# Reworked final normalisation and output tail of the fused layer, with a finer slot wait for weight splitting

A Trainium2 kernel in raw Bass, reviewed for correctness before it was run.

## The reference

~~~python
import jax, jax.numpy as jnp
from jax import lax
import numpy as np
D_MODEL = 2048
BATCH = 1
SEQ = 256
DEPTH = 1
N_MEM = 256
MLA_HEADS = 16
QK_NOPE_DIM = 128
QK_ROPE_DIM = 64
V_HEAD_DIM = 128
KV_LORA_RANK = 512
QK_HEAD_DIM = QK_NOPE_DIM + QK_ROPE_DIM
SOFTMAX_SCALE = QK_HEAD_DIM ** -0.5
ROPE_THETA = 10000.0
Q_BLOCK = 128
LRU_WIDTH = D_MODEL
LRU_BLOCKS = 16
LRU_BLOCK_DIM = LRU_WIDTH // LRU_BLOCKS
LRU_CONV_WIDTH = 4
LRU_C = 8.0
X_HEADS = 4
X_HEAD_DIM = 128
D_FF = 5632
FFN_CONV_WIDTH = 3
EPS = 1e-6
Q_COLS = MLA_HEADS * QK_HEAD_DIM
IN_SIZES = (Q_COLS, KV_LORA_RANK, QK_ROPE_DIM, LRU_WIDTH, LRU_WIDTH, D_MODEL, D_MODEL)
IN_COLS = sum(IN_SIZES)
IN_SPLIT_IDX = tuple(int(v) for v in np.cumsum(IN_SIZES)[:-1])
kernel_name = "hybrid_mla_rglru_gated_merge_layer"
def rmsnorm(x, g):
    x32 = x.astype(jnp.float32)
    y = x32 * lax.rsqrt(jnp.mean(x32 * x32, axis=-1, keepdims=True) + EPS)
    return (y * g.astype(jnp.float32)).astype(x.dtype)
def rope_tables(positions):
    inv_freq = ROPE_THETA ** (-jnp.arange(0, QK_ROPE_DIM, 2, dtype=jnp.float32) / QK_ROPE_DIM)
    ang = positions.astype(jnp.float32)[..., None] * inv_freq
    return jnp.cos(ang), jnp.sin(ang)
def apply_rope(x, cos, sin):
    x32 = x.astype(jnp.float32)
    x1, x2 = jnp.split(x32, 2, axis=-1)
    out = jnp.concatenate([x1 * cos - x2 * sin, x2 * cos + x1 * sin], axis=-1)
    return out.astype(x.dtype)
def causal_dwconv(x, w, b):
    k_width = w.shape[0]
    s = x.shape[1]
    xp = jnp.pad(x, ((0, 0), (k_width - 1, 0), (0, 0)))
    acc = b
    for k in range(k_width):
        acc = acc + xp[:, k:k + s] * w[k]
    return acc
def mla_attention(q_in, ckv, k_rope, positions, g_ckv, w_ukv):
    b, s, _ = q_in.shape
    cos, sin = rope_tables(positions)
    q = q_in.reshape(b, s, MLA_HEADS, QK_HEAD_DIM)
    q_nope, q_rope = q[..., :QK_NOPE_DIM], q[..., QK_NOPE_DIM:]
    q_rope = apply_rope(q_rope, cos[:, :, None], sin[:, :, None])
    q = jnp.concatenate([q_nope, q_rope], axis=-1)
    k_rope = apply_rope(k_rope, cos, sin)
    kv = (rmsnorm(ckv, g_ckv) @ w_ukv).reshape(b, s, MLA_HEADS, QK_NOPE_DIM + V_HEAD_DIM)
    k_nope, v = kv[..., :QK_NOPE_DIM], kv[..., QK_NOPE_DIM:]
    k = jnp.concatenate([k_nope, jnp.broadcast_to(k_rope[:, :, None], (b, s, MLA_HEADS, QK_ROPE_DIM))], axis=-1)
    n_blocks = s // Q_BLOCK
    q_blocks = q.reshape(b, n_blocks, Q_BLOCK, MLA_HEADS, QK_HEAD_DIM).transpose(1, 0, 2, 3, 4)
    starts = jnp.arange(n_blocks, dtype=jnp.int32) * Q_BLOCK
    k_idx = jnp.arange(s, dtype=jnp.int32)
    def one_block(args):
        qb, start = args
        sc = jnp.einsum('bqhd,bkhd->bhqk', qb, k).astype(jnp.float32) * SOFTMAX_SCALE
        q_idx = start + jnp.arange(Q_BLOCK, dtype=jnp.int32)
        mask = q_idx[:, None] >= k_idx[None, :]
        p = jax.nn.softmax(jnp.where(mask, sc, -jnp.inf), axis=-1)
        return jnp.einsum('bhqk,bkhd->bqhd', p.astype(v.dtype), v)
    o = lax.map(one_block, (q_blocks, starts))
    return o.transpose(1, 0, 2, 3, 4).reshape(b, s, MLA_HEADS * V_HEAD_DIM)
def rg_lru(x, w_rg, b_rg, w_ig, b_ig, lam):
    b, s, w = x.shape
    xh = x.reshape(b, s, LRU_BLOCKS, LRU_BLOCK_DIM)
    r = jax.nn.sigmoid(jnp.einsum('bshi,hij->bshj', xh, w_rg) + b_rg).reshape(b, s, w)
    i = jax.nn.sigmoid(jnp.einsum('bshi,hij->bshj', xh, w_ig) + b_ig).reshape(b, s, w)
    log_a = -LRU_C * r.astype(jnp.float32) * jax.nn.softplus(-lam.astype(jnp.float32))
    a = jnp.exp(log_a)
    u = jnp.sqrt(-jnp.expm1(2.0 * log_a)) * (i * x).astype(jnp.float32)
    def combine(left, right):
        a1, b1 = left
        a2, b2 = right
        return a1 * a2, a2 * b1 + b2
    _, h = lax.associative_scan(combine, (a, u), axis=1)
    return h.astype(x.dtype)
def setup_inputs(seed: int = 0) -> dict:
    key = jax.random.key(seed)
    ks = jax.random.split(key, 32)
    f32 = jnp.float32
    def nrm(k, shape, fan_in):
        return jax.random.normal(k, shape, f32) * (fan_in ** -0.5)
    def gain(k, shape):
        return 1.0 + 0.05 * jax.random.normal(k, shape, f32)
    def bias(k, shape):
        return 0.01 * jax.random.normal(k, shape, f32)
    L = DEPTH
    x = jax.random.normal(ks[0], (BATCH, SEQ, D_MODEL), f32)
    mem = jax.random.normal(ks[1], (BATCH, N_MEM, D_MODEL), f32)
    offset = jax.random.randint(ks[2], (BATCH, 1), 0, 1024, dtype=jnp.int32)
    positions = offset + jnp.arange(SEQ, dtype=jnp.int32)[None, :]
    a0 = jax.random.uniform(ks[3], (L, LRU_WIDTH), f32, 0.9, 0.999)
    sig = a0 ** (1.0 / LRU_C)
    lru_lambda = jnp.log(sig) - jnp.log1p(-sig)
    return {
        "x": x,
        "mem": mem,
        "positions": positions,
        "g_pre_mix": gain(ks[4], (L, D_MODEL)),
        "g_post_mix": gain(ks[5], (L, D_MODEL)),
        "w_in": nrm(ks[6], (L, D_MODEL, IN_COLS), D_MODEL),
        "g_ckv": gain(ks[7], (L, KV_LORA_RANK)),
        "w_ukv": nrm(ks[8], (L, KV_LORA_RANK, MLA_HEADS * (QK_NOPE_DIM + V_HEAD_DIM)), KV_LORA_RANK),
        "w_o_mla": nrm(ks[9], (L, MLA_HEADS * V_HEAD_DIM, D_MODEL), MLA_HEADS * V_HEAD_DIM),
        "w_conv_lru": nrm(ks[10], (L, LRU_CONV_WIDTH, LRU_WIDTH), LRU_CONV_WIDTH),
        "b_conv_lru": bias(ks[11], (L, LRU_WIDTH)),
        "w_rg": nrm(ks[12], (L, LRU_BLOCKS, LRU_BLOCK_DIM, LRU_BLOCK_DIM), LRU_BLOCK_DIM),
        "b_rg": bias(ks[13], (L, LRU_BLOCKS, LRU_BLOCK_DIM)),
        "w_ig": nrm(ks[14], (L, LRU_BLOCKS, LRU_BLOCK_DIM, LRU_BLOCK_DIM), LRU_BLOCK_DIM),
        "b_ig": bias(ks[15], (L, LRU_BLOCKS, LRU_BLOCK_DIM)),
        "lru_lambda": lru_lambda,
        "w_o_lru": nrm(ks[16], (L, LRU_WIDTH, D_MODEL), LRU_WIDTH),
        "w_out": nrm(ks[17], (L, D_MODEL, D_MODEL), D_MODEL),
        "g_pre_x": gain(ks[18], (L, D_MODEL)),
        "g_post_x": gain(ks[19], (L, D_MODEL)),
        "g_mem": gain(ks[20], (L, D_MODEL)),
        "w_cq": nrm(ks[21], (L, D_MODEL, X_HEADS * X_HEAD_DIM), D_MODEL),
        "w_ck": nrm(ks[22], (L, D_MODEL, X_HEADS * X_HEAD_DIM), D_MODEL),
        "w_cv": nrm(ks[23], (L, D_MODEL, X_HEADS * X_HEAD_DIM), D_MODEL),
        "w_co": nrm(ks[24], (L, X_HEADS * X_HEAD_DIM, D_MODEL), X_HEADS * X_HEAD_DIM),
        "g_pre_ffn": gain(ks[25], (L, D_MODEL)),
        "g_post_ffn": gain(ks[26], (L, D_MODEL)),
        "w_up": nrm(ks[27], (L, D_MODEL, 2 * D_FF), D_MODEL),
        "w_fconv": nrm(ks[28], (L, FFN_CONV_WIDTH, 2 * D_FF), FFN_CONV_WIDTH),
        "b_fconv": bias(ks[29], (L, 2 * D_FF)),
        "w_down": nrm(ks[30], (L, D_FF, D_MODEL), D_FF),
    }
def reference(x, mem, positions, g_pre_mix, g_post_mix, w_in, g_ckv, w_ukv, w_o_mla,
              w_conv_lru, b_conv_lru, w_rg, b_rg, w_ig, b_ig, lru_lambda, w_o_lru, w_out,
              g_pre_x, g_post_x, g_mem, w_cq, w_ck, w_cv, w_co,
              g_pre_ffn, g_post_ffn, w_up, w_fconv, b_fconv, w_down):
    b, s, _ = x.shape
    m = mem.shape[1]
    for l in range(DEPTH):
        h = rmsnorm(x, g_pre_mix[l])
        proj = h @ w_in[l]
        q_in, ckv, k_rope, lru_x, lru_y, gate_mla, gate_lru = jnp.split(proj, IN_SPLIT_IDX, axis=-1)
        o_mla = mla_attention(q_in, ckv, k_rope, positions, g_ckv[l], w_ukv[l]) @ w_o_mla[l]
        xc = causal_dwconv(lru_x, w_conv_lru[l], b_conv_lru[l])
        hr = rg_lru(xc, w_rg[l], b_rg[l], w_ig[l], b_ig[l], lru_lambda[l])
        o_lru = (hr * jax.nn.gelu(lru_y, approximate=True)) @ w_o_lru[l]
        merged = jax.nn.sigmoid(gate_mla) * o_mla + jax.nn.sigmoid(gate_lru) * o_lru
        x = x + rmsnorm(merged @ w_out[l], g_post_mix[l])
        h = rmsnorm(x, g_pre_x[l])
        mn = rmsnorm(mem, g_mem[l])
        cq = (h @ w_cq[l]).reshape(b, s, X_HEADS, X_HEAD_DIM)
        ck = (mn @ w_ck[l]).reshape(b, m, X_HEADS, X_HEAD_DIM)
        cv = (mn @ w_cv[l]).reshape(b, m, X_HEADS, X_HEAD_DIM)
        sc = jnp.einsum('bshd,bmhd->bhsm', cq, ck).astype(jnp.float32) * (X_HEAD_DIM ** -0.5)
        p = jax.nn.softmax(sc, axis=-1).astype(cv.dtype)
        co = jnp.einsum('bhsm,bmhd->bshd', p, cv).reshape(b, s, X_HEADS * X_HEAD_DIM)
        x = x + rmsnorm(co @ w_co[l], g_post_x[l])
        h = rmsnorm(x, g_pre_ffn[l])
        up = causal_dwconv(h @ w_up[l], w_fconv[l], b_fconv[l])
        gate, val = jnp.split(up, 2, axis=-1)
        x = x + rmsnorm((jax.nn.gelu(gate, approximate=True) * val) @ w_down[l], g_post_ffn[l])
    return x
_drawn_inputs = setup_inputs
def setup_inputs(seed=0):
    import zlib
    import numpy as np
    out = dict(_drawn_inputs(seed))
    spreads = {}
    factors = {'b_rg': 36.962, 'b_ig': 8.0, 'b_fconv': 8.0}
    for name, (base, spread) in spreads.items():
        noise = np.random.default_rng([zlib.crc32(name.encode()), seed]).standard_normal(out[name].shape)
        drawn = base * np.exp(spread * noise) if base else spread * noise
        out[name] = __import__('jax').numpy.asarray(drawn.astype(out[name].dtype))
    for name, factor in factors.items():
        out[name] = (out[name] * factor).astype(out[name].dtype)
    return out
~~~

## The kernel before

This version passed the check below.

Parts that the change does not touch are left out, as marked.

~~~python
from contextlib import ExitStack
import concourse.bass as bass
from concourse import mybir
F32 = mybir.dt.float32
F32R = mybir.dt.float32r
I32 = mybir.dt.int32
ALU = mybir.AluOpType
ACT = mybir.ActivationFunctionType
AX = mybir.AxisListType.X
P = 128
D = 2048
T = 256
KT = D // P
HEADS, NOPE, ROPE = 16, 128, 64
QH = NOPE + ROPE
RANK = 512
RT = RANK // P
XH = 4
DFF = 5632
FT = DFF // P
GROUPS = [(0, 16), (16, 16), (32, 12)]
EPS = 1e-6
SLOTS = 4
LEAD = 2
OFF_CKV = HEADS * QH
OFF_LX = OFF_CKV + RANK + ROPE
OFF_LY = OFF_LX + D
OFF_GM = OFF_LY + D
OFF_GL = OFF_GM + D
X_GROUPS = [(0, 1), (1, 1), (2, 2), (4, 2), (6, 2), (8, 4), (12, 4)]
X_GROUP = [n for n, (_, count) in enumerate(X_GROUPS) for _ in range(count)]
CKV_BANKS = [3, 7]
H_PAIRS = [(0, 1), (0, 6), (1, 0), (1, 1), (1, 2), (1, 4), (1, 5), (1, 6)]
# ... lines 34 to 36 left out
TWO_PI = (6.28125, 0.0019350051879882812, 3.019916050561733e-07)
MAGIC = 12582912.0
PI = 3.141592653589793
SCALE = QH ** -0.5
TERMS = [(0, 0), (1, 0), (0, 1)]
XSCALE = 128 ** -0.5
Q_ORDER = [1, 2, 0]
NEG = -1e30
G_PRE_MIX, G_POST_MIX, G_PRE_X, G_POST_X, G_MEM, G_PRE_FFN, G_POST_FFN, B_CONV = range(0, 128, 16)
W_CONV, B_RG, B_IG, LAM, G_CKV = 128, 192, 208, 224, 240
W_F, B_F = 256, 640
# ... lines 48 to 75 left out
class Tally:
    def __init__(self, eng, sem):
        self.eng, self.sem, self.n, self.off = eng, sem, 0, 0
    def mark(self, ins):
        ins.then_inc(self.sem, 1)
        self.n += 1
        return ins
    def now(self):
        return self.off + self.n
    def wait(self):
        self.eng.wait_ge(self.sem, self.now())
    def link(self, ins):
        self.mark(ins)
        self.wait()
PH_A = Phase(None, 1, [0] * 7 + [1])
PH_Q0 = Phase(PH_A, 1, [0, 0, 0, 3])
PH_UKV = Phase(PH_Q0, 2, [4] * 4)
PH_Q = Phase(PH_UKV, HEADS // 2 - 1, [0, 0, 0, 3])
PH_GM = Phase(PH_Q, 2, [0, 0, 0, 2] * 2, crosses=False)
PH_OM = Phase(PH_GM, 2, [0, 0, 0, 2] * 2, crosses=False)
PH_LRU = Phase(PH_OM, 8, [0, 2, 0, 2])
PH_OL = Phase(PH_LRU, 4, [0, 0, 0, 2] * 2, crosses=False)
PH_WO = Phase(PH_OL, 4, [0] * 4)
PH_CK = Phase(PH_WO, 1, [0, 2, 0, 2])
PH_CQ = Phase(PH_CK, 1, [0, 2, 0, 2])
PH_CV = Phase(PH_CQ, 1, [0, 2, 0, 2])
PH_CO = Phase(PH_CV, 1, [0] * 4)
# ... lines 103 to 107 left out
PIECES = _last.p_end
def build(nc, a, out):
# ... lines 110 to 120 left out
    with ExitStack() as ctx:
        def sb(name, shape, dt=F32):
            return ctx.enter_context(nc.sbuf_tensor(name, shape, dt))
        def sem(name):
            return ctx.enter_context(nc.semaphore(name))
        raw = sb("raw", [P, SLOTS, 2048])
        wsp = sb("wsp", [P, SLOTS, 2, 2048], F32R)
        hsp = sb("hsp", [P, KT, 2 * T], F32R)
        asp = sb("asp", [P, KT, 2 * T], F32R)
        big_a = sb("big_a", [P, KT, T])
        big_b = sb("big_b", [P, KT, T])
        scr = sb("scr", [P, 4096])
        cr = sb("cr", [P, 4, T])
        par = sb("par", [P, 6 * P])
        ident = sb("ident", [P, P])
        ones = sb("ones", [P, P])
        mask = sb("mask", [P, 3 * P])
        pos_i = sb("pos_i", [P, T + 1], I32)
        cur = sb("cur", [P, 512])
        st = sb("st", [P, 96])
        nst = sb("nst", [P, 4, 20])
        ps = ctx.enter_context(nc.psum_tensor("ps", [P, 8, 512], F32))
        def s(c, n=1):
            return scr[:, c * T:(c + n) * T]
        a_tok = big_a[:, :, :].rearrange("p (m k) t -> p m (k t)", m=2)
        b_tok = big_b[:, :, :].rearrange("p (m k) t -> p m (k t)", m=2)
        out_sb = raw[:, 0:2, :]
        x3_tok, y_tok = a_tok, b_tok
        g_row, sq_junk = raw[:, 2, :], raw[:, 3, :]
        yg = scr[:, :].rearrange("p (m d) -> p m d", m=2)
        ckv_tok = scr[:, 0:4 * T].rearrange("p (m d) -> p m d", m=2)
        ckv_junk = [s(8, 2), s(10, 2)]
        ckv_diag, x_diag = ([cur[:, n * P:(n + 1) * P] for n in at] for at in ((0, 1), (2, 3)))
        X_ROW, invf = pos_i[:, 0:T].bitcast(F32), pos_i[:, T:T + 1].bitcast(F32)
        HT = [scr[:, n * 512:(n + 1) * 512].rearrange("p (k t) -> p k t", k=2) for n in range(2)]
        KRAW, KR, COS, SIN = s(4), s(5), s(6), s(7)
        PR = [scr[:, 384 * e:384 * e + 384] for e in range(2)]
        PT = [scr[:, 2048 + 384 * e:2048 + 384 * e + 384] for e in range(2)]
        QRAW, QROPE, ROTT = s(11), s(12), s(13)
        QN = [s(14), s(15)]
        VC = scr[:, 768:1280].rearrange("p (m e d) -> p m e d", m=2, e=2)
        KC = [cur[:, e * T:(e + 1) * T] for e in range(2)]
        GW = cur[:, :].rearrange("p (g e j) -> p g e j", g=2, e=2)
        XR, XC, RG, IG = ([s(n), s(n + 1)] for n in (0, 2, 4, 6))
        TH, SQT, RC, YY = ([s(n), s(n + 1)] for n in (8, 10, 12, 14))
        OLG = [s(0, 2), s(2, 2)]
        CVT = scr[:, 0:4 * T].rearrange("p (m d) -> p m d", m=2)
        CKT = [s(12 + j) for j in range(4)]
        RR = s(11)
# ... lines 170 to 173 left out
        CQ = [big_b[:, j, :] for j in range(XH)]
        XP = [big_b[:, n:n + 2, :] for n in (4, 6, 8, 10)]
        UR, UC = [s(0), s(1), s(4), s(5)], [s(2), s(3), s(6), s(7)]
        HID = [s(12), s(13)]
# ... lines 178 to 204 left out
                             "y_act", "hrg", "hrg_hi", "hrg_lo"))
        lru_rc = sem("lru_rc")
        merged_out, m_turned, m_hi, m_lo = sem("merged_out"), sem("m_turned"), sem("m_hi"), sem("m_lo")
        mem_sq, mem_cols_in, mem_hi, mem_lo, mem_diag_made, mem_row_mm, mem_row_out = (
            sem(n) for n in ("mem_sq", "mem_cols_in", "mem_hi", "mem_lo", "mem_diag_made", "mem_row_mm", "mem_row_out"))
        rms_ready = sem("rms_ready")
        g_mix_in, wo_mm, wo_sq, wo_gain = (sem(n) for n in ("g_mix_in", "wo_mm", "wo_sq", "wo_gain"))
        x2_out, x2_sq, x2_scale, x2_turned, x2_hi, x2_lo = (
            sem(n) for n in ("x2_out", "x2_sq", "x2_scale", "x2_turned", "x2_hi", "x2_lo"))
        g_x_in, co_mm, co_sq, co_gain, diag_made = (sem(n) for n in ("g_x_in", "co_mm", "co_sq", "co_gain", "diag_made"))
        x3_turned, x3_hi, x3_lo, x3_sq, rr_mm = (sem(n) for n in ("x3_turned", "x3_hi", "x3_lo", "x3_sq", "rr_mm"))
        x3_out = [sem(f"x3_out{m}") for m in range(2)]
        up_ready, up_bias, up_conv, gelu_done, hid_out, hid_hi, hid_lo = (
            sem(n) for n in ("up_ready", "up_bias", "up_conv", "gelu_done", "hid_out", "hid_hi", "hid_lo"))
        dn_done, y_out, g_in = sem("dn_done"), sem("y_out"), sem("g_in")
        fin_sq, fin_out = sem("fin_sq"), sem("fin_out")
        def wo_ready(eng, n):
            if n % 4 == 3:
                eng.wait_ge(gemm_step, PH_WO.g0 + 8 * (n // 4 + 1))
            else:
                eng.wait_ge(wo_mm, 3 * (n // 4) + n % 4 + 1)
        def co_ready(eng, n):
            if n == 7:
                eng.wait_ge(gemm_step, PH_CO.g_end)
            else:
                eng.wait_ge(co_mm, n + 1)
        def wo_cols(n):
            return n // 2 % 2, slice((n // 4) * 1024 + (n % 2) * 512, (n // 4) * 1024 + (n % 2 + 1) * 512)
        def quarter(b):
            return slice(b * 512, (b + 1) * 512)
        half = RANK + ROPE
        def load_cols(eng, n):
            k, count = X_GROUPS[n]
            eng.dma_start(big_b[:, k:k + count, :], x_cols[:, k:k + count, :]).then_inc(x_in[n], 16)
        def load_rows(eng, m):
            eng.dma_start(a_tok[:, m, :], x_tok[:, m, :]).then_inc(x_rows_in[m], 16)
# ... lines 241 to 257 left out
        block = ctx.enter_context(nc.Block())
        def rounds(eng, ph, body, first_apart=False, last_apart=False):
            first, n = int(first_apart), ph.trips - last_apart
            if first_apart:
# ... lines 262 to 270 left out
        def _(sp):
            def piece(ph, i, c, k, cols, src):
                if not isinstance(i, int) or ph.p(i, c) >= SLOTS:
                    sp.wait_ge(lo_done, ph.p(i, c) - SLOTS + 1)
                slot = (ph.p0 + c) % SLOTS
                dst = raw[:, slot, 0:k * cols].rearrange("p (k c) -> p k c", k=k)
                sp.dma_start(dst, src).then_inc(landed[slot], 16)
            def wide(ph, i, c, w, col):
                h = KT // 2
# ... lines 280 to 301 left out
            load_cols(sp, 5)
            sp.dma_start(pos_i[:, :], a["angles"]).then_inc(pos_in, 16)
            first_cols(4)
            load_cols(sp, 6)
# ... lines 306 to 311 left out
            for c in range(1, 4):
                q_col(PH_Q0, 0, c, 0)
            sp.dma_start(par[:, KT:6 * P], a["tables"][:, KT:6 * P]).then_inc(par_in, 16)
            def ukv(i):
                for c in range(4):
# ... lines 317 to 343 left out
            plain(PH_CQ, w_cq)
            plain(PH_CV, w_cv)
            for c in range(4):
                piece(PH_CO, 0, c, 1, D, w_co[:, c:c + 1, :])
            for (f0, fn), up, dn in zip(GROUPS, PH_UP, PH_DN):
                def up_cols(i):
                    for c in range(4):
                        wide(up, i, c, w_up, i * T + f0 * P + (0 if c < 2 else DFF))
                rounds(sp, up, up_cols)
                def dn_rows(i):
                    for c in range(4):
                        piece(dn, i, c, 1, D, w_dn[:, bass.ds(i * 4 + f0 + c, 1), :])
                rounds(sp, dn, dn_rows)
            sp.wait_ge(lo_done, PIECES)
            sp.dma_start(g_row, a["g_post_ffn"].to_broadcast([P, D])).then_inc(g_in, 16)
            for m in range(2):
                for b in range(4):
                    sp.wait_ge(fin_out, 4 * m + b + 1)
                    cols = slice(b * 512, (b + 1) * 512)
                    sp.dma_start(out_tok[:, m, cols], out_sb[:, m, cols]).then_inc(out_stored, 16)
            sp.wait_ge(out_stored, 128)
        @block.tensor
        def _(pe):
            last_in = {}
            def enter(ph, banks):
                need = max([last_in[b] + 1 for n, b in enumerate(banks)
                            if b in last_in and last_in[b] > ph.t0 + n - len(banks)] or [0])
                if need:
                    pe.wait_ge(tile_out, need)
                for n, b in enumerate(banks):
                    last_in[b] = ph.t_end - len(banks) + n
            def claim(ph, i, j, back=4):
                if not isinstance(i, int) or ph.t(i, j) >= back:
                    pe.wait_ge(tile_out, ph.t(i, j) + 1 - back)
            def arrive(ph, i, c):
                pe.wait_ge(lo_done, ph.p(i, c) + 1)
            def feature_tile(ph, i, c, j, bank, slot, lhs, k0, kn, src, first, last, note):
# ... lines 381 to 388 left out
                if note:
                    mm.then_inc(gemm_step, 1)
            def token_tile(ph, bank, m, rhs, k0, kn, src, first, last, note):
                for k in range(kn):
# ... lines 393 to 401 left out
                if note:
                    mm.then_inc(gemm_step, 1)
            def wtile(slot, part, kn, k, c0, cn=P):
                return wsp[:, slot, part, 0:2048 // kn * kn].rearrange("p (k c) -> p k c", k=kn)[:, k, c0:c0 + cn]
            def wide_piece(ph, i, c, src, ready=None, paced=False):
                u, h = c // 2, c % 2
                arrive(ph, i, c)
# ... lines 409 to 417 left out
            def wide_unit(ph, i, u, src, between=None, ready=None):
                for c in (2 * u, 2 * u + 1):
                    wide_piece(ph, i, c, src, ready, paced=ready is not None)
                    if between:
                        between(c)
            def rows_mm(bank, src, k, m, c, cols, first, last):
                for t, (part, low) in enumerate(TERMS):
                    mm = pe.matmul(ps[:, bank, :], src[:, k, low * T + m * P:low * T + (m + 1) * P], wsp[:, c, part, cols],
# ... lines 426 to 713 left out
            def turn_x3(m, ks):
                for k in ks:
# ... lines 716 to 723 left out
                    if m:
                        mm.then_inc(x3_turned, 1)
            def keep_warm(count):
                for _ in range(count):
                    pe.matmul(ps[:, 1, 0:P], ident[:, :], ident[:, :], start=True, stop=True)
# ... lines 729 to 743 left out
            for n, ((f0, fn), up, dn) in enumerate(zip(GROUPS, PH_UP, PH_DN)):
                enter(up, [0, 1, 2, 3])
                if n:
                    pe.wait_ge(y_out, 8 * n - 4)
                def up_round(i, first=False):
                    def x3_ready(k):
                        if k in (3, 7):
# ... lines 751 to 767 left out
                else:
                    rounds(pe, up, up_round)
                def dn_mm(c, k, m, b, first, last):
                    return rows_mm(4 * m + b, hsp, k, m, c, quarter(b), first, last)
                if n:
                    pe.wait_ge(y_out, 8 * n)
                for k in range(fn - 4):
                    i, c = k // 4, k % 4
                    arrive(dn, i, c)
                    pe.wait_ge(hid_lo, f0 + k + 1)
                    for m in (1, 0):
                        if k == 0 and m == 0:
                            pe.wait_ge(tile_out, up.t_end)
                        for b in range(4):
                            mm = dn_mm(c, k, m, b, k == 0, False)
                    mm.then_inc(gemm_step, 1)
                i, last_ks = dn.trips - 1, range(fn - 4, fn)
                for c, k in enumerate(last_ks):
                    arrive(dn, i, c)
                    pe.wait_ge(hid_lo, f0 + k + 1)
                    for b in range(4):
                        mm = dn_mm(c, k, 0, b, False, c == 3)
                        if c == 3:
                            mm.then_inc(dn_done, 1)
                if n < len(GROUPS) - 1:
                    for c, k in enumerate(last_ks):
                        for b in range(4):
                            mm = dn_mm(c, k, 1, b, False, c == 3)
                            if c == 3 and b < 3:
                                mm.then_inc(dn_done, 1)
                        mm.then_inc(gemm_step, 1)
                else:
                    for b in range(4):
                        for c, k in enumerate(last_ks):
                            mm = dn_mm(c, k, 1, b, False, c == 3)
                        mm.then_inc(dn_done, 1)
        @block.scalar
        def _(act):
            act.dma_start(par[:, 0:KT], a["tables"][:, 0:KT]).then_inc(g_in0, 16)
            load_half(act, 0, 0)
            def root(n, out_, in_, scale=1.0):
                act.wait_ge(var_ready, n)
                act.activation(out_, in_, ACT.Sqrt, scale=scale).then_inc(root_ready, 1)
            def hi(ph, i, c):
                p0 = ph.p0 + c
                if isinstance(i, int) and ph.p(i, c) >= PIECES:
                    return
                if c >= SLOTS and c - SLOTS < ph.n:
                    act.wait_ge(gemm_step, ph.g(i, ph.used[c - SLOTS]))
                elif not isinstance(i, int) or ph.g(i, 0) > 0:
                    act.wait_ge(gemm_step, ph.g(i, 0))
                act.wait_ge(landed[p0 % SLOTS], ph.landed(i, c))
                n = piece_size(ph, i, c)
                act.activation(wsp[:, p0 % SLOTS, 0, 0:n], raw[:, p0 % SLOTS, 0:n], ACT.Copy).then_inc(hi_done, 1)
            def cross(ph, i, j, slot=None, bank=None, scaled=None, scale=1.0):
                slot = j % 4 if slot is None else slot
                bank = j % 4 if bank is None else bank
                act.wait_ge(gemm_step, ph.g(i, ph.done[j]))
                if not isinstance(i, int) or ph.t(i, j) >= 3:
                    act.wait_ge(tile_out, ph.t(i, j) - 2)
                if scaled is not None:
                    act.wait_ge(up_ready, scaled)
                act.activation(cr[:, slot, :], ps[:, bank, T:2 * T], ACT.Copy, scale=scale).then_inc(cross_done, 1)
            def gate(ph, i, j, bank, dst, scale=1.0):
                act.wait_ge(gemm_step, ph.g(i, ph.done[j]))
                act.wait_ge(tile_out, ph.t(i, j))
                act.activation(dst, ps[:, bank, :], ACT.Sigmoid, scale=scale).then_inc(tile_out, 1)
            act.wait_ge(consts_made, 1)
            act.activation(st[:, 95:96], ones[:, 0:1], ACT.Sqrt)
            def x_high(ks):
                for k in ks:
                    act.wait_ge(x_in[X_GROUP[k]], 16)
                    act.activation(hsp[:, k, 0:T], big_b[:, k, :], ACT.Copy, scale=par[:, G_PRE_MIX + k:G_PRE_MIX + k + 1]).then_inc(x_hi, 1)
            def x_square(m):
                act.wait_ge(x_rows_in[m], 16)
                act.activation(a_tok[:, m, :], a_tok[:, m, :], ACT.Square, accum_out=nst[:, 3, 8 + m:9 + m]).then_inc(x_sq, 1)
            def half_high(c, k):
                act.wait_ge(landed[c] if k else first_in[c], 16)
                cols = slice(k * half, (k + 1) * half)
                act.activation(wsp[:, c, 0, cols], raw[:, c, cols], ACT.Copy).then_inc(hi_done if k else first_hi, 1)
            half_high(0, 0)
            act.wait_ge(g_in0, 16)
# ... lines 850 to 869 left out
            for m in range(2):
                if m:
                    act.wait_ge(gemm_step, PH_A.g_end)
                else:
                    act.wait_ge(ckv_mm, 1)
                act.activation(ckv_junk[m], ps[:, CKV_BANKS[m], :], ACT.Square, accum_out=nst[:, 2, 8 + m:9 + m]).then_inc(ckv_sq, 1)
            root(2, nst[:, 2, 10:12], nst[:, 2, 8:10])
            hi(PH_Q0, 0, 2)
            def half_turn(src):
                for at in (0, 64):
                    for to, frm in ((at, at + 32), (at + 32, at)):
                        act.activation(ROTT[to:to + 32, :], src[frm:frm + 32, :], ACT.Copy).then_inc(rot_done, 1)
            hi(PH_Q0, 0, 3)
            act.wait_ge(angle_ready, 2)
# ... lines 884 to 1118 left out
            def x3_high(ks):
                for k in ks:
                    act.wait_ge(x3_turned, k - k % 2 + 2)
                    act.activation(asp[:, k, 0:T], ps[:, X3_BANKS[k // 2], (k % 2) * T:(k % 2 + 1) * T], ACT.Copy,
                                   scale=par[:, G_PRE_FFN + k:G_PRE_FFN + k + 1]).then_inc(x3_hi, 1)
            def x3_square(m):
                act.wait_ge(x3_out[m], 4)
                if m:
                    act.wait_ge(x3_sq, 1)
                else:
                    act.wait_ge(co_gain, 8)
                act.activation(x3_junk, a_tok[:, m, :], ACT.Square, accum_out=nst[:, 3, 8 + m:9 + m]).then_inc(x3_sq, 1)
            hi(PH_CO, 0, 4)
            hi(PH_CO, 0, 5)
# ... lines 1133 to 1145 left out
            for n, ((f0, fn), up, dn) in enumerate(zip(GROUPS, PH_UP, PH_DN)):
                def up_round(i, first=False):
                    def bias(v):
                        for e in range(2):
                            act.wait_ge(up_ready, i * 4 + 2 * f0 + 2 * v + e + 1)
                            m = i * 2 + f0 + e + v * FT
                            act.activation(UC[2 * v + e], UR[2 * v + e], ACT.Identity, scale=col(W_F + 2 * P, m),
                                           bias=col(B_F, m)).then_inc(up_bias, 1)
                    if not first:
                        for c in (2, 3):
# ... lines 1156 to 1167 left out
                    for e in range(2):
                        act.wait_ge(up_conv, i * 4 + 2 * f0 + e + 1)
                        act.activation(UC[e], UC[e], ACT.Gelu_apprx_tanh).then_inc(gelu_done, 1)
                    if not first:
# ... lines 1172 to 1174 left out
                    for e in range(2):
                        act.wait_ge(hid_out, i * 2 + f0 + e + 1)
                        act.activation(hsp[:, bass.ds(i * 2 + e, 1), 0:T].rearrange("p a t -> p (a t)"), HID[e],
                                       ACT.Copy).then_inc(hid_hi, 1)
                if n == 0:
                    up_round(0, first=True)
                    with act.Fori(1, up.trips) as i:
                        up_round(i)
                else:
                    rounds(act, up, up_round)
                def dn_round(i):
                    for c in range(4):
                        hi(dn, i, c + LEAD)
                rounds(act, dn, dn_round, last_apart=(n == len(GROUPS) - 1))
            act.wait_ge(lo_done, PIECES)
            for m in range(2):
                for b in range(4):
                    act.wait_ge(y_out, 8 * (len(GROUPS) - 1) + 4 * m + b + 1)
                    act.activation(sq_junk[:, b * 512:(b + 1) * 512], y_tok[:, m, b * 512:(b + 1) * 512], ACT.Square,
                                   accum_out=st[:, 40 + 4 * m + b:41 + 4 * m + b]).then_inc(fin_sq, 1)
                root(9 + m, st[:, 4 + m:5 + m], st[:, 2 + m:3 + m])
        @block.vector
        def _(dve):
            own = Tally(dve, dve_self)
            def lo(ph, i, c):
                p0 = ph.p0 + c
                if isinstance(i, int) and ph.p(i, c) >= PIECES:
                    return
                dve.wait_ge(hi_done, ph.p(i, c) + 1)
                n, slot = piece_size(ph, i, c), p0 % SLOTS
                dve.tensor_tensor(wsp[:, slot, 1, 0:n], raw[:, slot, 0:n], wsp[:, slot, 0, 0:n].bitcast(F32),
                                  ALU.subtract).then_inc(lo_done, 1)
            def add(ph, i, j, dst, slot=None, bank=None):
                slot = j % 4 if slot is None else slot
                bank = j % 4 if bank is None else bank
                dve.wait_ge(cross_done, ph.x(i, j) + 1)
                return dve.tensor_tensor(dst, ps[:, bank, 0:T], cr[:, slot, :], ALU.add)
            def tile_at(buf, m):
                return buf[:, bass.ds(m, 1), :].rearrange("p a t -> p (a t)")
            def small_rms(n, src_sem, count):
                dve.wait_ge(src_sem, count)
                dve.tensor_scalar(st[:, 2:4], st[:, 0:2], 1.0 / D, EPS, ALU.mult, ALU.add).then_inc(var_ready, 1)
                dve.wait_ge(root_ready, n)
                newton(st[:, 2:4], st[:, 4:6], st[:, 6:8], st[:, 26:28])
            def newton(v, root_, r0, r):
                own.link(dve.reciprocal(r0, root_))
                own.link(dve.tensor_tensor(r, r0, r0, ALU.mult))
                own.link(dve.tensor_tensor(r, r, v, ALU.mult))
                own.link(dve.tensor_scalar(r, r, -0.5, 1.5, ALU.mult, ALU.add))
                ins = dve.tensor_tensor(r, r, r0, ALU.mult)
                ins.then_inc(rms_ready, 1)
                rms_n[0] += 1
                dve.wait_ge(rms_ready, rms_n[0])
            rms_n = [0]
            def tok_rms(n, norm, ms, sq_sem, count):
                v, root_, r0, r = (nst[:, norm, at + ms.start:at + ms.stop] for at in (8, 10, 12, 14))
                dve.wait_ge(sq_sem, count)
                own.link(dve.tensor_reduce(v, nst[:, norm, 0:8].rearrange("p (m b) -> p m b", m=2)[:, ms, :], AX, ALU.add))
                dve.tensor_scalar(v, v, 1.0 / D, EPS, ALU.mult, ALU.add).then_inc(var_ready, 1)
                dve.wait_ge(root_ready, n)
                newton(v, root_, r0, r)
            def x_low(ks):
# ... lines 1237 to 1662 left out
            for n, ((f0, fn), up, dn) in enumerate(zip(GROUPS, PH_UP, PH_DN)):
                n0 = own.n
                def up_round(i, first=False):
# ... lines 1666 to 1668 left out
                    def unit(v):
# ... lines 1670 to 1672 left out
                        for e in range(2):
                            m = i * 2 + f0 + e + v * FT
                            dve.wait_ge(up_bias, i * 4 + 2 * f0 + 2 * v + e + 1)
                            buf, src = UC[2 * v + e], UR[2 * v + e]
                            own.mark(dve.scalar_tensor_tensor(out=buf[:, 1:T], in0=src[:, 0:T - 1], scalar=col(W_F + P, m),
                                                              in1=buf[:, 1:T], op0=ALU.mult, op1=ALU.add))
                        for e in range(2):
                            m = i * 2 + f0 + e + v * FT
                            dve.wait_ge(dve_self, own.now() - 1 + e)
                            buf, src = UC[2 * v + e], UR[2 * v + e]
                            dve.scalar_tensor_tensor(out=buf[:, 2:T], in0=src[:, 0:T - 2], scalar=col(W_F, m),
# ... lines 1684 to 1686 left out
                    if first:
                        v = nst[:, 3, 8:10]
                        dve.wait_ge(x3_sq, 2)
                        dve.tensor_scalar(v, v, 1.0 / D, EPS, ALU.mult, ALU.add).then_inc(var_ready, 1)
                    sums(0)
                    if first:
                        dve.wait_ge(root_ready, 8)
                        newton(v, nst[:, 3, 10:12], nst[:, 3, 12:14], nst[:, 3, 14:16])
                        for m in range(2):
# ... lines 1696 to 1708 left out
                    for e in range(2):
                        dve.wait_ge(hid_hi, i * 2 + f0 + e + 1)
                        m = hsp[:, bass.ds(i * 2 + e, 1), :].rearrange("p a t -> p (a t)")
                        dve.tensor_tensor(m[:, T:2 * T], HID[e], m[:, 0:T].bitcast(F32), ALU.subtract).then_inc(hid_lo, 1)
                    assert own.n == base[0] + 4
                base = [own.n]
# ... lines 1715 to 1720 left out
                own.n, own.off = base[0] + 4 * up.trips, 0
                def dn_y(m, b):
                    if n < len(GROUPS) - 1 and (m, b) == (1, 3):
                        dve.wait_ge(gemm_step, dn.g_end)
                    else:
                        dve.wait_ge(dn_done, 7 * n + 4 * m + b + 1)
                    y, src = y_tok[:, m, b * 512:(b + 1) * 512], ps[:, 4 * m + b, :]
                    if n == 0:
                        dve.tensor_copy(y, src).then_inc(y_out, 1)
                    else:
                        dve.tensor_tensor(y, y, src, ALU.add).then_inc(y_out, 1)
                with dve.Fori(0, dn.trips - 1) as i:
                    for c in range(4):
                        lo(dn, i, c + LEAD)
                lo(dn, dn.trips - 1, 2)
                lo(dn, dn.trips - 1, 3)
                if n < len(GROUPS) - 1:
                    for b in range(4):
                        dn_y(0, b)
                    lo(dn, dn.trips - 1, 4)
                    lo(dn, dn.trips - 1, 5)
                    for b in range(4):
                        dn_y(1, b)
            def gain(m, b):
                cols = slice(b * 512, (b + 1) * 512)
                dve.wait_ge(y_out, 8 * (len(GROUPS) - 1) + 4 * m + b + 1)
                own.mark(dve.tensor_tensor(yg[:, m, cols], y_tok[:, m, cols], g_row[:, cols], ALU.mult))
            def fin_rms(m):
                v, root_, r0, r = (st[:, at + m:at + m + 1] for at in (2, 4, 6, 26))
                dve.wait_ge(fin_sq, 4 * m + 4)
                own.link(dve.tensor_reduce(st[:, 48 + m:49 + m], st[:, 40 + 4 * m:44 + 4 * m], AX, ALU.add))
                dve.tensor_scalar(v, st[:, 48 + m:49 + m], 1.0 / D, EPS, ALU.mult, ALU.add).then_inc(var_ready, 1)
                dve.wait_ge(root_ready, 9 + m)
                newton(v, root_, r0, r)
            def fin(m, b):
                cols = slice(b * 512, (b + 1) * 512)
                dve.scalar_tensor_tensor(out=out_sb[:, m, cols], in0=yg[:, m, cols], scalar=st[:, 26 + m:27 + m],
                                         in1=x3_tok[:, m, cols], op0=ALU.mult, op1=ALU.add).then_inc(fin_out, 1)
            dve.wait_ge(lo_done, PIECES)
            for b in range(4):
                dn_y(0, b)
            dve.wait_ge(g_in, 16)
            for b in range(4):
                gain(0, b)
            fin_rms(0)
            own.wait()
            for b in range(4):
                dn_y(1, b)
                fin(0, b)
                gain(1, b)
            fin_rms(1)
            own.wait()
            for b in range(4):
                fin(1, b)
        @block.gpsimd
        def _(pool):
            own = Tally(pool, pool_self)
            own.mark(pool.memset(ident[:, :], 0.0))
            pool.memset(ones[:, :], 1.0).then_inc(consts_made, 1)
            own.wait()
            pool.affine_select(out=ident[:, :], in_=ident[:, :], compare_op=ALU.not_equal, fill=1.0, base=0,
                               pattern=[[-1, P]], channel_multiplier=1).then_inc(consts_made, 1)
            own.link(pool.memset(mask[:, :], 0.0))
            for q in range(2):
                blk = mask[:, 2 * q * P:(2 * q + 1) * P]
                ins = pool.affine_select(out=blk, in_=blk, compare_op=ALU.is_ge, fill=NEG, base=0, pattern=[[-1, P]],
                                         channel_multiplier=1)
                ins.then_inc(mask_made, 1)
            def attention(u):
                if not isinstance(u, int):
                    pool.wait_ge(pv_done, u)
                pool.tensor_copy(cur[:, :].rearrange("p (e t) -> p e t", e=2), big_a[:, bass.ds(u * 2, 2), :]).then_inc(kv_cur, 1)
                pool.tensor_copy(scr[:, 768:1280].rearrange("p (m d) -> p m d", m=2), b_tok[:, :, bass.ds(u * T, T)]).then_inc(kv_cur, 1)
                for e in range(2):
                    pool.wait_ge(sums_inv, u * 2 + e + 1)
                    for q in range(2):
                        n = 2 * e + q
                        blk = PR[e][:, P * q:P * q + P * (q + 1)]
                        inv = st[:, 20 + n:21 + n].to_broadcast([P, P * (q + 1)])
                        pool.tensor_tensor(blk, blk, inv, ALU.mult).then_inc(probs_ready, 1)
            pool.wait_ge(tile_out, PH_UKV.t_end)
            attention(0)
            with pool.Fori(1, HEADS // 2) as u:
                attention(u)
            n0 = own.n
            def y_mult(i):
                for e in range(2):
                    pool.wait_ge(y_act, i * 2 + e + 1)
                    pool.wait_ge(lru_scan, i * 2 + e + 1)
                    pool.tensor_tensor(YY[e], YY[e], TH[e], ALU.mult).then_inc(hrg, 1)
            def lru(i):
                own.n, own.off = n0, i * 6
                if not isinstance(i, int) or i:
                    y_mult(i - 1)
                for e in range(2):
                    pool.wait_ge(gates_act, i * 4 + 2 * e + 2)
                    own.mark(pool.tensor_tensor(IG[e], IG[e], XC[e], ALU.mult))
                    pool.wait_ge(lru_root, i * 2 + e + 1)
                    pool.wait_ge(lru_rc, i * 2 + e + 1)
                    own.mark(pool.tensor_tensor(SQT[e], SQT[e], RC[e], ALU.mult))
                    own.link(pool.tensor_scalar(RC[e], RC[e], 2.0, -1.0, ALU.mult, ALU.add))
                    pool.tensor_tensor(SQT[e], SQT[e], IG[e], ALU.mult).then_inc(lru_a, 1)
                assert own.n == n0 + 6
            rounds(pool, PH_LRU, lru, first_apart=True)
            y_mult(PH_LRU.trips - 1)
            own.n, own.off = n0 + 6 * PH_LRU.trips, 0
            for (f0, fn), up in zip(GROUPS, PH_UP):
                def up_round(i):
                    for e in range(2):
                        done = i * 2 + f0 + e
                        pool.wait_ge(gelu_done, done + 1)
                        pool.wait_ge(up_conv, i * 4 + 2 * f0 + 2 + e + 1)
                        if not isinstance(i, int) or f0:
                            pool.wait_ge(hid_lo, i * 2 + f0)
                        pool.tensor_tensor(HID[e], UC[e], UC[2 + e], ALU.mult).then_inc(hid_out, 1)
                rounds(pool, up, up_round, first_apart=(f0 == 0))
NAMES = ["x", "mem", "g_post_mix", "w_in", "w_ukv", "w_o_mla", "w_rg", "w_ig", "w_o_lru", "w_out",
         "g_post_x", "w_cq", "w_ck", "w_cv", "w_co", "g_post_ffn", "w_up", "w_down"]
TABLES = [(G_PRE_MIX, "g_pre_mix"), (G_PRE_X, "g_pre_x"), (G_MEM, "g_mem"), (G_PRE_FFN, "g_pre_ffn"), (B_CONV, "b_conv_lru"),
          (W_CONV, "w_conv_lru"), (B_RG, "b_rg"), (B_IG, "b_ig"), (LAM, "lru_lambda"), (G_CKV, "g_ckv"), (B_F, "b_fconv")]
def kernel(**inputs):
# ... lines 1842 to 1861 left out
    aps = {name: nc.dram_tensor(f"in_{name}", v.shape, mybir.dt.from_np(v.dtype), kind="ExternalInput").ap()
           for name, v in arrays.items()}
    out = nc.dram_tensor("out", (1, T, D), F32, kind="ExternalOutput").ap()
# ... lines 1865 to 1868 left out
~~~

## The change

The change shortens the tail after the last down-projection. The last 512-column tile is finished in two halves, the second in a freed PSUM bank. The vector engine interleaves its evacuation, gain and scaling work, and the scalar engine carries the sum of squares forward as a running bias so that little remains after the last half. One output quarter is formed on the tensor engine as identity times residual plus diagonal scale times gained rows, and is stored from the scalar queue. The weight-split wait on the scalar engine is also narrowed to the step that frees its own slot.

~~~diff
--- before.py
+++ after.py
@@ -137,8 +137,9 @@
         mask = sb("mask", [P, 3 * P])
         pos_i = sb("pos_i", [P, T + 1], I32)
         cur = sb("cur", [P, 512])
         st = sb("st", [P, 96])
+        eps = sb("eps", [P, 1])
         nst = sb("nst", [P, 4, 20])
         ps = ctx.enter_context(nc.psum_tensor("ps", [P, 8, 512], F32))
         def s(c, n=1):
             return scr[:, c * T:(c + n) * T]
@@ -146,8 +147,9 @@
         b_tok = big_b[:, :, :].rearrange("p (m k) t -> p m (k t)", m=2)
         out_sb = raw[:, 0:2, :]
         x3_tok, y_tok = a_tok, b_tok
         g_row, sq_junk = raw[:, 2, :], raw[:, 3, :]
+        LAST = [slice(D - 512 + h * T, D - 512 + (h + 1) * T) for h in range(2)]
         yg = scr[:, :].rearrange("p (m d) -> p m d", m=2)
         ckv_tok = scr[:, 0:4 * T].rearrange("p (m d) -> p m d", m=2)
         ckv_junk = [s(8, 2), s(10, 2)]
         ckv_diag, x_diag = ([cur[:, n * P:(n + 1) * P] for n in at] for at in ((0, 1), (2, 3)))
@@ -216,9 +218,10 @@
         x3_out = [sem(f"x3_out{m}") for m in range(2)]
         up_ready, up_bias, up_conv, gelu_done, hid_out, hid_hi, hid_lo = (
             sem(n) for n in ("up_ready", "up_bias", "up_conv", "gelu_done", "hid_out", "hid_hi", "hid_lo"))
         dn_done, y_out, g_in = sem("dn_done"), sem("y_out"), sem("g_in")
-        fin_sq, fin_out = sem("fin_sq"), sem("fin_out")
+        fin_sq, fin_out, y_half, y_part, y_gain, fin_scale, fin_diag, fin_mm, fin_first = (
+            sem(n) for n in ("fin_sq", "fin_out", "y_half", "y_part", "y_gain", "fin_scale", "fin_diag", "fin_mm", "fin_first"))
         def wo_ready(eng, n):
             if n % 4 == 3:
                 eng.wait_ge(gemm_step, PH_WO.g0 + 8 * (n // 4 + 1))
             else:
@@ -355,14 +358,16 @@
                         piece(dn, i, c, 1, D, w_dn[:, bass.ds(i * 4 + f0 + c, 1), :])
                 rounds(sp, dn, dn_rows)
             sp.wait_ge(lo_done, PIECES)
             sp.dma_start(g_row, a["g_post_ffn"].to_broadcast([P, D])).then_inc(g_in, 16)
-            for m in range(2):
-                for b in range(4):
-                    sp.wait_ge(fin_out, 4 * m + b + 1)
-                    cols = slice(b * 512, (b + 1) * 512)
-                    sp.dma_start(out_tok[:, m, cols], out_sb[:, m, cols]).then_inc(out_stored, 16)
-            sp.wait_ge(out_stored, 128)
+            def store(m, cols, count):
+                sp.wait_ge(fin_out, count)
+                sp.dma_start(out_tok[:, m, cols], out_sb[:, m, cols]).then_inc(out_stored, 16)
+            for b in range(4):
+                store(0, quarter(b), b + 1)
+            for b in range(1, 4):
+                store(1, quarter(b), 4 + b)
+            sp.wait_ge(out_stored, 16 * 8)
         @block.tensor
         def _(pe):
             last_in = {}
             def enter(ph, banks):
@@ -781,13 +786,15 @@
                         for b in range(4):
                             mm = dn_mm(c, k, m, b, k == 0, False)
                     mm.then_inc(gemm_step, 1)
                 i, last_ks = dn.trips - 1, range(fn - 4, fn)
-                for c, k in enumerate(last_ks):
-                    arrive(dn, i, c)
-                    pe.wait_ge(hid_lo, f0 + k + 1)
+                for cs in ((0,), (1,), (2,), (3,)) if n < len(GROUPS) - 1 else ((0,), (1,), (2, 3)):
+                    for c in cs:
+                        arrive(dn, i, c)
+                        pe.wait_ge(hid_lo, f0 + last_ks[c] + 1)
                     for b in range(4):
-                        mm = dn_mm(c, k, 0, b, False, c == 3)
+                        for c in cs:
+                            mm = dn_mm(c, last_ks[c], 0, b, False, c == 3)
                         if c == 3:
                             mm.then_inc(dn_done, 1)
                 if n < len(GROUPS) - 1:
                     for c, k in enumerate(last_ks):
@@ -796,12 +803,25 @@
                             if c == 3 and b < 3:
                                 mm.then_inc(dn_done, 1)
                         mm.then_inc(gemm_step, 1)
                 else:
-                    for b in range(4):
+                    for b in range(3):
                         for c, k in enumerate(last_ks):
                             mm = dn_mm(c, k, 1, b, False, c == 3)
                         mm.then_inc(dn_done, 1)
+                    for h in range(2):
+                        if h:
+                            pe.wait_ge(y_out, 8 * n + 1)
+                        for c, k in enumerate(last_ks):
+                            for t, (part, low) in enumerate(TERMS):
+                                mm = pe.matmul(ps[:, 0 if h else 7, 0:T], hsp[:, k, low * T + P:low * T + 2 * P], wsp[:, c, part, LAST[h]],
+                                               start=(h == 1 and c == 0 and t == 0), stop=(c == 3 and t == 2))
+                        mm.then_inc(dn_done, 1)
+                    pe.wait_ge(y_out, 8 * n + 2)
+                    pe.matmul(ps[:, 1, :], ident[:, :], x3_tok[:, 1, quarter(0)], start=True, stop=False)
+                    pe.wait_ge(y_gain, 1)
+                    pe.wait_ge(fin_diag, 1)
+                    pe.matmul(ps[:, 1, :], diag[0], yg[:, 1, quarter(0)], start=False, stop=True).then_inc(fin_mm, 1)
         @block.scalar
         def _(act):
             act.dma_start(par[:, 0:KT], a["tables"][:, 0:KT]).then_inc(g_in0, 16)
             load_half(act, 0, 0)
@@ -813,8 +833,10 @@
                 if isinstance(i, int) and ph.p(i, c) >= PIECES:
                     return
                 if c >= SLOTS and c - SLOTS < ph.n:
                     act.wait_ge(gemm_step, ph.g(i, ph.used[c - SLOTS]))
+                elif isinstance(i, int) and i and ph.n == SLOTS:
+                    act.wait_ge(gemm_step, ph.g(i - 1, ph.used[c]))
                 elif not isinstance(i, int) or ph.g(i, 0) > 0:
                     act.wait_ge(gemm_step, ph.g(i, 0))
                 act.wait_ge(landed[p0 % SLOTS], ph.landed(i, c))
                 n = piece_size(ph, i, c)
@@ -1186,14 +1208,41 @@
                     for c in range(4):
                         hi(dn, i, c + LEAD)
                 rounds(act, dn, dn_round, last_apart=(n == len(GROUPS) - 1))
             act.wait_ge(lo_done, PIECES)
-            for m in range(2):
-                for b in range(4):
-                    act.wait_ge(y_out, 8 * (len(GROUPS) - 1) + 4 * m + b + 1)
-                    act.activation(sq_junk[:, b * 512:(b + 1) * 512], y_tok[:, m, b * 512:(b + 1) * 512], ACT.Square,
-                                   accum_out=st[:, 40 + 4 * m + b:41 + 4 * m + b]).then_inc(fin_sq, 1)
-                root(9 + m, st[:, 4 + m:5 + m], st[:, 2 + m:3 + m])
+            act.activation(st[:, 95:96], ones[:, 0:1], ACT.Sqrt)
+            def y_square(m, cols, at):
+                act.activation(sq_junk[:, cols], y_tok[:, m, cols], ACT.Square, accum_out=st[:, at:at + 1]).then_inc(fin_sq, 1)
+            y0 = 8 * (len(GROUPS) - 1)
+            for b in range(4):
+                act.wait_ge(y_out, y0 + b + 1)
+                y_square(0, quarter(b), 40 + b)
+            root(9, st[:, 4:5], st[:, 2:3])
+            rest = [eps[:, :], st[:, 49:50], st[:, 54:55], st[:, 55:56], st[:, 51:52]]
+            def y_rest(b):
+                act.wait_ge(fin_sq, 5 + b)
+                if b:
+                    act.wait_ge(y_part, b)
+                act.activation(rest[b + 1], st[:, 44 + b:45 + b], ACT.Identity, scale=1.0 / D, bias=rest[b]).then_inc(
+                    var_ready if b == 3 else y_part, 1)
+            for b in range(3):
+                act.wait_ge(y_out, y0 + 4 + b + 1)
+                y_square(1, quarter(b), 44 + b)
+                y_rest(b)
+            act.wait_ge(y_half, 1)
+            y_square(1, LAST[0], 47)
+            y_rest(3)
+            act.wait_ge(y_half, 2)
+            y_square(1, LAST[1], 48)
+            act.wait_ge(fin_sq, 9)
+            act.wait_ge(var_ready, 10)
+            act.activation(st[:, 5:6], st[:, 48:49], ACT.Sqrt, scale=1.0 / D, bias=st[:, 51:52]).then_inc(root_ready, 1)
+            act.wait_ge(fin_scale, 1)
+            act.activation(diag[0], ident[:, :], ACT.Copy, scale=st[:, 27:28]).then_inc(fin_diag, 1)
+            act.wait_ge(fin_mm, 1)
+            act.activation(out_sb[:, 1, quarter(0)], ps[:, 1, :], ACT.Copy).then_inc(fin_first, 1)
+            act.wait_ge(fin_first, 1)
+            act.dma_start(out_tok[:, 1, quarter(0)], out_sb[:, 1, quarter(0)]).then_inc(out_stored, 16)
         @block.vector
         def _(dve):
             own = Tally(dve, dve_self)
             def lo(ph, i, c):
@@ -1740,43 +1789,80 @@
                     lo(dn, dn.trips - 1, 4)
                     lo(dn, dn.trips - 1, 5)
                     for b in range(4):
                         dn_y(1, b)
-            def gain(m, b):
-                cols = slice(b * 512, (b + 1) * 512)
+            def gain(m, b, done=None):
+                cols = quarter(b)
                 dve.wait_ge(y_out, 8 * (len(GROUPS) - 1) + 4 * m + b + 1)
-                own.mark(dve.tensor_tensor(yg[:, m, cols], y_tok[:, m, cols], g_row[:, cols], ALU.mult))
-            def fin_rms(m):
-                v, root_, r0, r = (st[:, at + m:at + m + 1] for at in (2, 4, 6, 26))
-                dve.wait_ge(fin_sq, 4 * m + 4)
-                own.link(dve.tensor_reduce(st[:, 48 + m:49 + m], st[:, 40 + 4 * m:44 + 4 * m], AX, ALU.add))
-                dve.tensor_scalar(v, st[:, 48 + m:49 + m], 1.0 / D, EPS, ALU.mult, ALU.add).then_inc(var_ready, 1)
-                dve.wait_ge(root_ready, 9 + m)
-                newton(v, root_, r0, r)
-            def fin(m, b):
-                cols = slice(b * 512, (b + 1) * 512)
+                ins = dve.tensor_tensor(yg[:, m, cols], y_tok[:, m, cols], g_row[:, cols], ALU.mult)
+                if done is None:
+                    own.mark(ins)
+                else:
+                    ins.then_inc(done, 1)
+            def scale_rows(nv, root_, r0, t, r):
+                own.link(dve.reciprocal(r0, root_))
+                own.link(dve.scalar_tensor_tensor(out=t, in0=r0, scalar=nv, in1=r0, op0=ALU.mult, op1=ALU.mult))
+                return dve.scalar_tensor_tensor(out=r, in0=t, scalar=1.5, in1=r0, op0=ALU.add, op1=ALU.mult)
+            def fin(m, cols):
                 dve.scalar_tensor_tensor(out=out_sb[:, m, cols], in0=yg[:, m, cols], scalar=st[:, 26 + m:27 + m],
                                          in1=x3_tok[:, m, cols], op0=ALU.mult, op1=ALU.add).then_inc(fin_out, 1)
+            def c1(n):
+                return st[:, n:n + 1]
+            def y_norm(nv, total):
+                dve.wait_ge(fin_sq, 4)
+                own.link(dve.tensor_reduce(total, st[:, 40:44], AX, ALU.add))
+                dve.tensor_scalar(c1(2), total, 1.0 / D, EPS, ALU.mult, ALU.add).then_inc(var_ready, 1)
+                own.link(dve.tensor_scalar(nv, total, -0.5 / D, -0.5 * EPS, ALU.mult, ALU.add))
             dve.wait_ge(lo_done, PIECES)
-            for b in range(4):
-                dn_y(0, b)
+            dn_y(0, 0)
+            dn_y(0, 1)
             dve.wait_ge(g_in, 16)
-            for b in range(4):
-                gain(0, b)
-            fin_rms(0)
+            gain(0, 0)
+            dn_y(0, 2)
+            gain(0, 1)
+            dn_y(0, 3)
+            gain(0, 2)
+            y_norm(c1(52), c1(50))
+            gain(0, 3)
+            dve.wait_ge(root_ready, 9)
+            own.link(scale_rows(c1(52), c1(4), c1(6), c1(8), c1(26)))
+            dn_y(1, 0)
+            gain(1, 0, y_gain)
+            fin(0, quarter(0))
+            fin(0, quarter(1))
+            dn_y(1, 1)
+            gain(1, 1)
+            fin(0, quarter(2))
+            fin(0, quarter(3))
+            dn_y(1, 2)
+            gain(1, 2)
+            y0, n_dn = 8 * (len(GROUPS) - 1), 7 * (len(GROUPS) - 1)
+            dve.wait_ge(dn_done, n_dn + 8)
+            y = [y_tok[:, 1, LAST[h]] for h in range(2)]
+            dve.tensor_tensor(y[0], y[0], ps[:, 7, 0:T], ALU.add).then_inc(y_half, 1)
+            own.mark(dve.tensor_tensor(y[1], y[1], ps[:, 7, T:2 * T], ALU.add))
+            dve.wait_ge(y_half, 1)
+            own.mark(dve.tensor_tensor(yg[:, 1, LAST[0]], y[0], g_row[:, LAST[0]], ALU.mult))
+            dve.wait_ge(dn_done, n_dn + 9)
+            dve.wait_ge(dve_self, own.now() - 1)
+            dve.tensor_tensor(y[1], y[1], ps[:, 0, 0:T], ALU.add).then_inc(y_half, 1)
+            dve.wait_ge(y_half, 2)
+            own.mark(dve.tensor_tensor(yg[:, 1, LAST[1]], y[1], g_row[:, LAST[1]], ALU.mult))
+            dve.wait_ge(var_ready, 10)
+            own.link(dve.tensor_scalar(c1(53), c1(51), -0.5, None, ALU.mult))
+            dve.wait_ge(fin_sq, 9)
+            own.link(dve.scalar_tensor_tensor(out=c1(53), in0=c1(48), scalar=-0.5 / D, in1=c1(53), op0=ALU.mult, op1=ALU.add))
+            dve.wait_ge(root_ready, 10)
+            scale_rows(c1(53), c1(5), c1(7), c1(9), c1(27)).then_inc(fin_scale, 1)
+            dve.wait_ge(fin_scale, 1)
             own.wait()
-            for b in range(4):
-                dn_y(1, b)
-                fin(0, b)
-                gain(1, b)
-            fin_rms(1)
-            own.wait()
-            for b in range(4):
-                fin(1, b)
+            for b in range(1, 4):
+                fin(1, quarter(b))
         @block.gpsimd
         def _(pool):
             own = Tally(pool, pool_self)
             own.mark(pool.memset(ident[:, :], 0.0))
+            pool.memset(eps[:, :], EPS)
             pool.memset(ones[:, :], 1.0).then_inc(consts_made, 1)
             own.wait()
             pool.affine_select(out=ident[:, :], in_=ident[:, :], compare_op=ALU.not_equal, fill=1.0, base=0,
                                pattern=[[-1, P]], channel_multiplier=1).then_inc(consts_made, 1)
~~~

## The check

The check is the build for the chip, then a run in the instruction-level simulator with its race detector on. The run must end, and the outputs must be finite and agree with the reference within bounds. The ways it can end:

A. it passes
B. a data race: two accesses to the same memory (SBUF, PSUM or DRAM) that nothing orders, a PSUM bank conflict among them
C. a semaphore race: a wait that different increments can meet, or an increment or clear that is not ordered with a wait and can change what the wait sees
D. deadlock or hang: instructions wait on each other for ever, whether the build finds the cycle, the simulator stops, or the run times out
E. NaN or inf turns up in an output or on the way
F. wrong values: finite, but they differ from the reference by more than the check allows
G. a read of memory that was never written or still holds another tile's data, or an access out of bounds
H. the build refuses the kernel: no space, an operand or instruction that the hardware rules do not allow, or a check of the builder such as low-precision accumulation
I. the chip stops the program with an error

## The review, before the run

**Split last tile (banks 7, 0, 1).** Bank 7 holds columns 1536–2047 of the second token block, accumulated over all k but the last four.
- h=0 adds the last four k to `ps[:, 7, 0:T]` with start false.
- h=1 puts its four k in `ps[:, 0, 0:T]` with start true. Columns T:2T of bank 7 therefore stay partial, and DVE adds both parts into `y[1]`. The sum is complete.
- Stationary slice `low * T + P:low * T + 2 * P` is the m=1 slice of `rows_mm`, and `LAST[h]` covers 1536–1791 and 1792–2047.
- Bank 0 is reused after `pe.wait_ge(y_out, 8 * n + 1)`, which is 17. Two earlier groups gave 16, so 17 is `dn_y(0, 0)`. Bank 1 waits for 18, `dn_y(0, 1)`.
- While DVE reads bank 7, PE writes banks 0 and 1. While DVE reads bank 0, PE can only be in bank 1. No bank is shared.
- DVE reads T:2T of bank 7 from a group whose stop flag covered only 0:T. The Trainium skill's PSUM page allows a synchronised read of a partial sum and says the stop flag has no effect on hardware. A stricter simulator check is a small risk.

**dn_done.** There are 7 per earlier group, so 14. Then come 4 for m=0 (the regrouped `(2, 3)` still ends with c == 3), 3 for b<3 and 2 for the halves, ending at 23. DVE waits for 19, 20, 21, 22 and 23, which all match.

**Self-ordering on DVE.** The second add into `y[1]` waits for `own.now() - 1`. The marks are the first add and then the LAST[0] gain, so this value is the first add. Both gains of the last quarter follow y_half 1 and 2. `own.wait()` precedes the final `fin` calls. `scale_rows` links each step.

**ACT chain.** fin_sq goes 4, then 5, 6, 7, 8, 9. `y_rest(b)` waits for 5+b and for y_part ≥ b.
- Columns 49, 54, 55, 51 carry eps plus partial sums over D. The root adds column 48 over D.
- DVE's `c1(53)` is −0.5 times the same value, and (t + 1.5)·r0 is the Newton step.
- var_ready reaches 9 from DVE and 10 from ACT. ACT has already waited for 9 in `root(9, ...)`, so the two increments are ordered.

**PE output quarter.** `diag[0]` waits for fin_scale. The second matmul waits for y_gain and fin_diag. ACT reads bank 1 after fin_mm and starts the DMA after fin_first. x3 was finished long before y_out 18. ident and diag are square, so the product is a row scale. `diag` is defined in code not shown. It should lie outside scr, because yg fills all of scr.

**Stores.** fin_out is 1–4 and then 5–7. SP issues seven DMAs and ACT one; the single wait is for 128, the full total, so mixed order does no harm.

**Reused raw slots.** out_sb, g_row and sq_junk are all behind lo_done ≥ PIECES. The second use of sq_junk follows var_ready 9, which follows fin_sq 4.

**`hi` wait.** With n equal to SLOTS, piece c of trip i reuses the slot of piece c of trip i−1. `ph.g(i - 1, ph.used[c])` is that reader's step. In the last group, trip 2 piece 2 waits for trip 1 piece 2. The step follows both m passes, so high and low parts are both free. `used` is not shown, but the older branch uses it the same way.

**eps.** The memset has no increment of its own. The ones memset after it on the same engine increments consts_made, and ACT waits for that. Later pool-to-ACT handshakes also cover it. Visible buffers total about 221 KiB of 224, so a 4-byte column fits.

**Deadlock.** ACT and DVE alternate through fin_sq, var_ready, root_ready and y_half. PE waits only on work that needs earlier PE steps. No cycle was found.

**Least trusted:** the partial read of bank 7, then the unsignalled eps memset and the unseen `diag`.

A 78%, B 7%, C 3%, D 2%, E 1%, F 3%, G 2%, H 3%, I 1%.

Forecast: A

## The result

The version passed the check. It also gave the right result on a Trainium2 chip.

## Which parts matter

Each of these was run through the same check:

- the change without its part at lines 800 to 804 (from `for b in range(4):`) of the kernel before: deadlocked ("DeadlockException: Deadlock detected! / simulate(): machine quiescent with 7 timeline(s) still parked — deadlock: /   core 0 I-10449: parked on SemWait { wait: SyncWait { sync_type: semaphore, id: 223, ant_name: Some("dn_done"), wait_mode: sem_ge_imm, wait_value: Some(23), wait_reg: None }, receive_overhead_ns: 11 }")
- the change without its part at lines 817 to 1195 (from `elif not isinstance(i, int) or ph.g(i, 0) > 0:`) of the kernel before: deadlocked ("DeadlockException: Deadlock detected! / simulate(): machine quiescent with 13 timeline(s) still parked — deadlock: /   core 0 I-10451: parked on SemWait { wait: SyncWait { sync_type: semaphore, id: 154, ant_name: Some("var_ready"), wait_mode: sem_ge_imm, wait_value: Some(10), wait_reg: None }, receive_overhead_ns: 7 }")
- the change without its part at lines 1744 to 1779 (from `def gain(m, b):`) of the kernel before: read memory that it had not written, or went out of bounds ("RuntimeError: Attempt to read data for sbuf tensor eps (id: 21) accessed memory that's uninitialized")

## Why

The passing run and the three runs with a part left out agree with one account. The tail holds because PE, ACT and DVE were changed together, and their semaphore totals meet.

**dn_done.** Groups 0 and 1 give 7 each, so 14. Group 2 gives 4 for the first token block, 3 from `for b in range(3):` and 2 from the halves, so 23. DVE asks for `n_dn + 8` = 22 and `n_dn + 9` = 23. Putting back only the old PE loop gives four increments for the second block, and the total stops at 22. DVE then sits at its wait for 23, with nothing left on PE to raise it. The reported deadlock names exactly that wait.

**var_ready.** DVE raises it to 9 in `y_norm`, and ACT raises it to 10 in `y_rest(3)`. The two increments come from different engines. They are ordered because ACT waits for 9 in `root(9, st[:, 4:5], st[:, 2:3])` first.

With the ACT part taken out, the old ACT loop reaches m=1, b=3 and waits for y_out 24. The new DVE code gives 16 + 4 + 3 = 23, because the last quarter signals `y_half` instead. ACT therefore stops before it could raise anything more. DVE, further down its own code, parks at `dve.wait_ge(var_ready, 10)`, the wait in the message.

**eps.** `rest[0]` is `eps[:, :]`, read by `y_rest(0)`. The third run went back to the old DVE tail and also lost `pool.memset(eps[:, :], EPS)`. ACT still got y_out 21, squared the quarter and read a column that nothing had written. So that run shows the memset is needed; it does not test the new DVE order. In the full version the memset stands before the `ones` memset on Pool, which increments consts_made, and ACT waits for that near its start.

**Banks 7, 0 and 1.** The first half adds into bank 7 with start false. The second half starts afresh in bank 0, and its start is true only where `h == 1 and c == 0 and t == 0`. DVE adds both the partial `ps[:, 7, T:2 * T]` and bank 0 into `y[1]`, so every k is counted once. On the chip, a start on each c would keep only the last c in bank 0 and give wrong values (not run). Bank 0 is free at y_out 17 and bank 1 at 18. A wait one lower on either would let PE write a bank that DVE may still be reading (not run).

**Same-engine read after write.** The second add into `y[1]` follows `dve.wait_ge(dve_self, own.now() - 1)`. The last two marks are the first add and the LAST[0] gain, so this value names the first add. The Trainium skill's VectorE page reports stale reads between consecutive DVE instructions without a semaphore. One gain stands between the two adds here, and that page says one intervening DVE instruction also removed the stale reads it measured. Subtracting 2 would still leave no semaphore wait that orders the second add after the first (not run).

**Numbers.** Columns 49, 54, 55 and 51 carry eps plus sums over D, and the root adds column 48 over D. `c1(53)` is −0.5 times that same total, and `scale_rows` computes (t + 1.5)·r0, one Newton step. A term left out of one of the two would leave the root and the step working from different variances (not run).

**Not settled.** The narrower `hi` wait was removed only together with the ACT tail, so no run isolates it. By the code, in the last trip of the last group it waits for the step of trip 1 that read the same slot, and `used` stands in lines left out. No run isolates the `(2, 3)` regrouping of PE steps or the new store split. Where `diag` lives is also in lines left out; for it, only the passed check and the right result on the chip speak.

## On a chip

The version also gave the right result on a Trainium2 chip, so the simulator pass and the chip agree here. The Trainium skill's PSUM page says a bank collision depends on two engines meeting in time, so one good chip run does not by itself prove the order; the waits in the code carry that. Nothing shown gives the speed gained.

## The review in hindsight

The forecast was right. The step that decided it was the count of dn_done to 23 and of var_ready to 10, each tied to its increments on another engine. Two of the runs with a part left out stopped at those same two values, 23 and 10. The review also named the eps memset as a place to distrust. The third run shows that the memset is needed, but it says nothing of the order that the review doubted.

One argument was thinner than it looked. "Visible buffers total about 221 KiB of 224, so a 4-byte column fits" measures against the full partition, while the SBUF page puts the usable part at about 208 KiB after the DMA scratch. The visible buffers of the version before already exceed that figure and it passed the build, so 208 KiB was not the limit that this build applied. What shows the fit is that this version passed the build too.

## What to carry to other kernels

When a last tile is split into halves that signal a new semaphore, recount the old ones from zero on every engine: here one dn_done increment fewer left DVE waiting for 23, and an engine still on the old counts would have waited for y_out 24 against a total of 23. When two engines raise one semaphore and a wait asks for less than the full total, find the wait that orders the second increment after the first. A constant column read as a bias needs a write and a signal that covers it; with the write gone, the simulator stopped on an uninitialised read.
